# A change to a kernel

A Trainium2 kernel in raw Bass. Each change is traced through the code before it is run; then its result is given, and at the end why.

## The inputs

From the reference program:

~~~python
D_MODEL = 1024
BATCH = 1
SEQ = 512
DEPTH = 2
MIX_WIDTH = D_MODEL
ATTN_HEAD_DIM = 128
ATTN_HEADS = (MIX_WIDTH // 2) // ATTN_HEAD_DIM
ATTN_WIDTH = ATTN_HEADS * ATTN_HEAD_DIM
IDX_HEADS = 8
IDX_HEAD_DIM = 64
TOPK_MAX = 256
LRU_WIDTH = MIX_WIDTH - ATTN_WIDTH
LRU_BLOCKS = 8
LRU_BLOCK = LRU_WIDTH // LRU_BLOCKS
CONV_WIDTH = 4
LRU_C = 8.0
D_FF = 4 * D_MODEL
ROPE_THETA = 10000.0
Q_BLOCK = 128
LN_EPS = 1e-5
N_MOD = 6
SPLIT_SIZES = (ATTN_WIDTH, ATTN_WIDTH, ATTN_WIDTH,
               IDX_HEADS * IDX_HEAD_DIM, IDX_HEAD_DIM, IDX_HEADS,
               LRU_WIDTH, LRU_WIDTH)
IN_COLS = sum(SPLIT_SIZES)
kernel_name = "hymba_dsa_rglru_deepnorm_adaln"
~~~

The reference program's inputs, by name, type and shape:

~~~text
x: float32 [1, 512, 1024]
c: float32 [1, 1024]
positions: int32 [1, 512]
w_mod: float32 [2, 1024, 6144]
b_mod: float32 [2, 6144]
w_in: float32 [2, 1024, 3144]
conv_w: float32 [2, 4, 512]
conv_b: float32 [2, 512]
w_gate_a: float32 [2, 8, 64, 64]
b_gate_a: float32 [2, 512]
w_gate_x: float32 [2, 8, 64, 64]
b_gate_x: float32 [2, 512]
lru_lambda: float32 [2, 512]
g_attn_out: float32 [2, 512]
g_lru_out: float32 [2, 512]
w_out: float32 [2, 1024, 1024]
ln1_g: float32 [2, 1024]
ln1_b: float32 [2, 1024]
w_up: float32 [2, 1024, 4096]
w_down: float32 [2, 4096, 1024]
ln2_g: float32 [2, 1024]
ln2_b: float32 [2, 1024]
~~~

## The kernel

This version passes the check below. Parts that the changes do not touch are left out, as marked.

~~~python
import numpy as np
import concourse.bass as bass
from concourse import mybir
from contextlib import ExitStack
F32 = mybir.dt.float32
F32R = mybir.dt.float32r
I32 = mybir.dt.int32
ALU = mybir.AluOpType
ACT = mybir.ActivationFunctionType
AX_X = mybir.AxisListType.X
P = 128
DEPTH, D, T, DFF = 2, 1024, 512, 4096
DK = D // P
TT = T // P
HEADS, DH = 4, 128
IDX_HEADS, IDX_DH = 8, 64
# ... lines 17 to 19 left out
LT = LW // P
CONV = 4
LRU_C = 8.0
# ... lines 23 to 46 left out
VEC = {}
# ... lines 48 to 51 left out
    VEC[_name] = (_at, _n)
    _at += _n
NV = _at
# ... lines 55 to 57 left out
FIRST_STAGES = DK // 2
MOD_ROWS = LATE_PAIRS // 2
QUAD = 32
QUADS = P // QUAD
# ... lines 62 to 99 left out
def trunk_kernel(nc, A, out):
    ctx = ExitStack()
    with ctx:
        top = [(nc.sbuf_base + 63) // 64 * 64]
        def place(nbytes):
            at = top[0]
# ... lines 106 to 108 left out
        def sb(name, shape, dt=F32, at=None):
            n = 4 * int(np.prod(shape[1:]))
            return nc.alloc_sbuf_tensor_at(name, shape, dt, offset=place(n) if at is None else at)
        K2 = 4 * T
# ... lines 113 to 125 left out
        b_last = sb("b_last", [P, D], F32, a_at + 10 * K2)
        b_at = place(16 * K2)
        b_hi = sb("b_hi", [P, DK, T], F32R, b_at)
        b_lo = sb("b_lo", [P, DK, T], F32R, b_at + 8 * K2)
# ... lines 130 to 132 left out
        q = sb("q_rot", [P, HEADS, T], F32, b_at + 4 * K2)
        k = sb("k_rot", [P, HEADS, T], F32, b_at + 8 * K2)
        v = sb("v_tok", [P, TT, AW], F32, b_at + 12 * K2)
# ... lines 136 to 138 left out
        w_lo_at = place(8 * K2)
        w_lo = sb("w_lo", [P, PAIRS, 2, T], F32R, w_lo_at)
        kiwi_raw = sb("kiwi_raw", [P, DK, KIWI], F32, b_at + 12 * K2)
        kiwi_hi = sb("kiwi_hi", [P, DK, KIWI], F32R, b_at + 12 * K2 + 4 * DK * KIWI)
        kiwi_lo = sb("kiwi_lo", [P, DK, KIWI], F32R, b_at + 12 * K2 + 8 * DK * KIWI)
# ... lines 144 to 153 left out
        xc_at = place(4 * K2)
        xc = sb("xc", [P, LT, T], F32, xc_at)
        first_mod = [sb(f"first_mod{n}", [P, DK, 2 * P], F32, at) for n, at in enumerate(
            [mod_at, mod_at + 4 * K2, b_at + 8 * K2, b_at + 12 * K2, xr_at, xc_at, mod_at, mod_at + 4 * K2])]
        yg_at = place(4 * K2)
# ... lines 159 to 166 left out
        c_rows = sb("c_rows", [DK, P], F32, acc_at + 2 * K2)
        ln_s = sb("ln_s", [P, T], F32, acc_at)
        ln_q = sb("ln_q", [P, T], F32, acc_at + K2)
        causal = sb("causal", [P, TT * P])
        full_at = place(2 * K2)
        rel = sb("idx_rel", [P, 2, T], F32, full_at)
        probs_t = sb("probs_t", [P, 2, T], F32, full_at)
        full = sb("unsplit", [P, 2, T], F32, full_at)
        diag = sb("diag", [P, TT, P], F32, full_at)
        diag_l = sb("diag_lru", [P, TT, P], F32, yg_at)
        mod_rows = sb("mod_rows", [P, T], F32, yg_at + K2)
        at_full = sb("attn_full", [P, 2, T], F32, yg_at + 2 * K2)
        rope_at = place(4 * K2)
        ring = sb("turned_ring", [P, RING, T], F32, rope_at)
        relu = sb("ff_relu", [P, 2, T], F32, rope_at)
        ffsq = sb("ff_square", [P, 2, T], F32, rope_at + 2 * K2)
        attn_lo = sb("attn_lo", [P, HEADS, T], F32R, rope_at)
        pos = sb("positions_b", [P, T], I32, rope_at)
        turns_i = sb("turns_i", [P, T], I32, rope_at + K2)
        posf = sb("positions_f", [P, T], F32, rope_at + 2 * K2)
        stage = sb("vec_rows", [P, DEPTH, P], F32, full_at)
        blk = sb("gate_blocks", [P, 2, LT, P])
        vecs = sb("vecs", [P, DEPTH, P])
        vec = sb("vec", [P, NV])
        ident = sb("ident", [P, P])
        ones_d = sb("ones_d", [P, P])
        csil = sb("csil", [P, DK])
        csil_w = sb("csil_window", [P, DK, 2 * MOD_ROWS - 1])
# ... lines 195 to 206 left out
        spt = sb("spt", [P, 4, DEPTH, LT])
        negm, rsum, rinv = (small[:, n, :] for n in range(3))
        attn_ss, mix_var, mix_root = small[:, 3, 0:TT], small[:, 3, TT:TT + 2 * TT], stat[:, 4:6, :].rearrange("p a t -> p (a t)")
        banks = [ctx.enter_context(nc.psum_tensor(f"bank{b}", [P, T], F32)) for b in range(8)]
        def sem(name):
            return ctx.enter_context(nc.semaphore(name))
# ... lines 213 to 222 left out
        mod_used = sem("mod_used")
# ... lines 224 to 239 left out
        sq_ready = sem("squares_ready")
        ln_sq_s, ln_q_s, ln_s_s = sem("ln_squared"), sem("ln_q_added"), sem("ln_s_added")
        var_done, root_done = sem("var_done"), sem("root_done")
        diag_done = sem("diag_done")
# ... lines 244 to 250 stand in the diff
        p_pe, p_act, p_dve = sem("p_pe"), sem("p_act"), sem("p_dve")
        p_ang, p_sin = sem("p_angles"), sem("p_sines")
        y_turned = [sem(f"y_turned{b}") for b in range(8)]
        gb_in, y_centred, y_rooted, y_scaled, stored = (sem(n) for n in ("gb_in", "y_centred", "y_rooted", "y_scaled", "stored"))
# ... lines 255 to 261 left out
            def settle(self):
                if self.n:
                    self.eng.wait_ge(self.s, self.n)
# ... lines 265 to 269 left out
        def layers(eng, body):
            for l in range(DEPTH):
# ... lines 272 to 276 left out
        def vcol(name, j=0, n=1, src=vec):
            at, _ = VEC[name]
            return vec[:, at + j:at + j + n]
# ... lines 280 to 289 left out
        def pair_views(name, p):
# ... lines 291 to 293 left out
            for s in range(2):
                for head in range(2):
                    src = raw[:, p, s, :].rearrange("p (m head half d) -> p head m half d", m=4, head=2, half=2)[:, head]
                    hi, lo = (w[:, p, s, :].rearrange("p (m half head d) -> p head m half d", m=4, head=2, half=2)[:, head]
                              for w in (w_hi, w_lo))
                    pieces.append((src, hi, lo))
            return pieces
        block = ctx.enter_context(nc.Block())
        def load_first_mod(eng, s, half):
            col = half * D + s * 2 * P
            eng.dma_start(first_mod[2 * s + half][:, :, :], A["w_mod"][0, :, col:col + 2 * P]
                          .rearrange("(k p) n -> p k n", p=P)).then_inc(first_mod_in[2 * s + half], 16)
        @block.sync
        def _(sp):
            def load_pair(src, l, name, p, c=None):
                g = group_at(name, l, c)
                sp.wait_ge(lo_split, g * PAIRS + (p + 1))
                sp.sem_inc(loads_begun, 1)
                sp.dma_start(raw[:, p, :, :], src).then_inc(raw_in[p], 16)
            def load_in(l, name, p):
                load_pair(A["w_in"][l, 2 * p * P:(2 * p + 2) * P, COL[name]:COL[name] + T]
                          .rearrange("(k p) n -> p k n", p=P), l, name, p)
            for s in range(FIRST_STAGES):
# ... lines 317 to 322 stand in the diff
                    for p in range(PAIRS):
                        if l or name != "qi":
                            load_in(l, name, p)
                    if name == "qi":
                        sp.wait_ge(full_s[7], uses_before(7, "out13", l))
                        sp.wait_ge(mod_used, 4)
                        sp.sem_inc(loads_begun, 1)
                        sp.dma_start(kiwi_raw[:, :, :], A["w_in"][l, :, COL["kiwi"]:COL["kiwi"] + KIWI]
# ... lines 331 to 345 left out
                chunks(sp, l, chunk)
            layers(sp, layer)
            sp.wait_ge(full_s[7], uses_before(7, "up13", DEPTH - 1, NC - 1) + 1)
            for dst, name in ((g_last, "ln2_g"), (b_last, "ln2_b")):
                sp.dma_start(dst[:, :], A[name][DEPTH - 1:DEPTH, :].broadcast_to([P, D])).then_inc(gb_in, 16)
            def store(n, half):
                sp.dma_start(out[0, n * P:(n + 1) * P, half * T:(half + 1) * T],
                             ys[:, n, half * T:(half + 1) * T]).then_inc(stored, 16)
            for n in range(TT):
                sp.wait_ge(y_left, n + 1)
                store(n, 0)
                sp.wait_ge(y_right, n + 1)
                store(RIGHT_ORDER[n], 1)
            sp.wait_ge(stored, 16 * 2 * TT)
        @block.gpsimd
        def _(pool):
            gp = nc.gpsimd
            gp.memset(ident[:, :], 0.0).then_inc(p_const, 1)
            pool.wait_ge(p_const, 1)
            gp.affine_select(out=ident[:, :], in_=ident[:, :], compare_op=ALU.not_equal, fill=1.0, base=0,
                             pattern=[[-1, P]], channel_multiplier=1).then_inc(p_const, 1)
# ... lines 367 to 376 stand in the diff
            last_block = causal[:, (TT - 1) * P:]
            gp.affine_select(out=last_block, in_=last_block, compare_op=ALU.is_ge, fill=-BIG, base=0,
                             pattern=[[-1, P]], channel_multiplier=1).then_inc(p_const, 1)
            gp.memset(ones_d[:, :], 1.0 / D).then_inc(p_const, 1)
            gp.memset(blk[:, :, :, :], 0.0).then_inc(p_const, 1)
# ... lines 382 to 388 stand in the diff
                for g, name in enumerate(("w_gate_a", "w_gate_x")):
                    for par in range(2):
                        pool.dma_start(blk[64 * par:64 * par + 64, g, :, 64 * par:64 * par + 64],
                                       A[name][l, :, :, :].rearrange("(t two) c d -> two c t d", two=2)[par])\
# ... lines 393 to 402 left out
                for n in range(LATE_PAIRS):
                    pool.wait_ge(mod_used, l * MOD_PAIRS + (NEXT_PAIRS + n + 1 - MR))
# ... lines 405 to 412 left out
                def next_loads(c):
                    for n in range(2):
                        pool.wait_ge(mod_used, l * MOD_PAIRS + c * 2 + (NEXT_PAIRS + LATE_PAIRS + n + 1 - MR))
                        pool.dma_start(mod_raw[:, n, :, :], A["w_mod"][l + 1, :, bass.ds(c * T + 2 * n * P, 2 * P)]
                                       .rearrange("(k p) n -> p k n", p=P)).then_inc(mod_in[n], 16)
                def sums(at):
                    for m in range(1, DK - 1):
                        pool.wait_ge(ln_sq_s, at * DK + (m + 1))
                        if m > 1:
                            pool.wait_ge(ln_q_s, at * (DK - 2) + (1 + m))
                        gp.tensor_tensor(ln_q[:, :], ln_q[:, :], ln_sq[:, m % 2, :], ALU.add).then_inc(ln_q_s, 1)
                if l < DEPTH - 1:
                    next_loads(0)
                sums(l * 2)
                if l < DEPTH - 1:
# ... lines 428 to 436 left out
        def _(pe):
            mm = nc.tensor.matmul
            def turn(dst, src, idn):
                return nc.tensor.transpose(dst, src, idn)
# ... lines 441 to 450 stand in the diff
                    pe.wait_ge(first_rows_s, s)
                for half in range(2):
                    pe.wait_ge(first_mod_in[2 * s + half], 16)
                    for kk in range(DK):
                        at = kk % QUADS * QUAD
                        last = mm(banks[7][at:at + MOD_ROWS, half * 2 * P:(half + 1) * 2 * P],
                                  csil_w[:, kk, MOD_ROWS - 1:2 * MOD_ROWS - 1], first_mod[2 * s + half][:, kk, :],
                                  start=(half == 0 and kk < QUADS), stop=(half == 1 and kk >= DK - QUADS))
                    last.then_inc(mod_used, 1)
                pe.wait_ge(x_in[s], 16)
                for m in (2 * s, 2 * s + 1):
                    if s:
                        pe.wait_ge(x_scaled, m - 1)
                    for n in range(TT):
                        last = turn(banks[5 + m % 2][:, n * P:(n + 1) * P], xs[:, n, m * P:(m + 1) * P], ident[:, :])
                    last.then_inc(x_turned, 1)
            def first_cols(s):
                pe.wait_ge(first_rows_s, s + 1)
                for t in range(TT):
                    at = DK + s * TT + t
                    last = mm(banks[4][:, at:at + 1], first_rows[:, s % 2, t * P:(t + 1) * P], quad_rows[:, 0:1],
                              start=True, stop=True)
                last.then_inc(first_cols_s, 1)
            def summed_pair(col, tiles, count):
# ... lines 475 to 478 left out
                last.then_inc(mod_used, 1)
            def late_mod(l, n):
# ... lines 481 to 485 left out
                for kk in range(DK):
                    at = kk % QUADS * QUAD
                    o = banks[7][at:at + MOD_ROWS, n % 2 * 2 * P:(n % 2 + 1) * 2 * P]
                    last = mm(o, csil_w[:, kk, MOD_ROWS - 1 - row:2 * MOD_ROWS - 1 - row], mod_raw[:, n % MR, kk, :],
                              start=(n == 0 and kk < QUADS), stop=(n == LATE_PAIRS - 1 and kk >= DK - QUADS))
                last.then_inc(mod_used, 1)
# ... lines 492 to 564 left out
            def turn_left():
                for b in range(4):
                    pe.wait_ge(free_s[b], uses_before(b, f"down0{b}", DEPTH - 1, NC - 1) + 1)
                for n in range(TT):
                    turn_y(n, n, range(4)).then_inc(y_turned[n], 1)
            def last_norm(l, n):
                def add(col, src, first=False, stop=False):
                    for t in range(TT):
                        last = mm(banks[4][:, col + t:col + t + 1], src[:, t * P:(t + 1) * P], ones_d[:, 0:1],
# ... lines 574 to 593 left out
            def layer_norm(l, tail, n):
                def add(col, src, first=False, stop=False):
                    for t in range(TT):
                        last = mm(banks[4][:, col + t:col + t + 1], src[:, t * P:(t + 1) * P], ones_d[:, 0:1],
# ... lines 598 to 617 left out
            def layer(l):
# ... lines 619 to 621 left out
                    for t in range(TT):
                        last = mm(banks[7][:, t * MOD_ROWS:(t + 1) * MOD_ROWS], mod_rows[:, t * P:(t + 1) * P],
                                  quad_rows[:, :], start=True, stop=True)
                    last.then_inc(mods_turned, 1)
# ... lines 626 to 631 stand in the diff
                    pe.wait_ge(p_const, 9)
                    late_mod(l, 0)
                else:
                    group("qi", l, a_high, a_low, a_ready(l * 2 * DK), between={HALF: lambda: late_mod(l, 0)})
# ... lines 636 to 646 left out
                def turn_v(m):
                    def run():
                        pe.wait_ge(free_s[m], uses_before(m, f"v{m}", l) + 1)
                        pe.wait_ge(free_s[4], uses_before(4, f"vt{m}", l))
                        for n in range(TT):
                            last = turn(banks[4][:, n * P:(n + 1) * P], ring[:, ring_of("v", m), n * P:(n + 1) * P], ident[:, :])
                        last.then_inc(full_s[4], 1)
                    return run
                def turn_wi():
                    pe.wait_ge(free_s[4], uses_before(4, "kiwi", l) + 1)
                    pe.wait_ge(free_s[4], uses_before(4, "wi", l))
                    for n in range(TT):
                        last = turn(banks[4][:, n * IDX_HEADS:(n + 1) * IDX_HEADS],
                                    ring[64:64 + IDX_HEADS, ring_of("kiwi"), n * P:(n + 1) * P],
                                    ident[64:64 + IDX_HEADS, 64:64 + IDX_HEADS])
# ... lines 662 to 737 left out
                def turn_tile(i):
                    def run():
                        b = 5 + i % 2
                        pe.wait_ge(root_diag_s, l * TT + (i + 1))
                        pe.wait_ge(free_s[b], uses_before(b, f"at{i}", l))
# ... lines 743 to 755 left out
                def chunk(l, c, last):
# ... lines 757 to 759 left out
                    if l < DEPTH - 1:
# ... lines 761 to 764 left out
                    group("down1", l, b_high, b_low, nothing, c, spaced=last, between={HALF: turn_left} if last and l == DEPTH - 1 else None,
                          mods_before=l * (NC + 1) + c + 3 if l < DEPTH - 1 else None)
                chunks(pe, l, chunk)
                if l < DEPTH - 1:
# ... lines 769 to 773 left out
        def _(act):
            af = nc.scalar.activation
            act.dma_start(c_rows[:, :], A["c"].rearrange("b (t p) -> (b t) p", p=P)).then_inc(p_in_c, 16)
            for name, (at, n) in VEC.items():
                src = A[name]
                if name == "conv_w":
# ... lines 780 to 799 stand in the diff
                if p < PAIRS - 1:
                    act.wait_ge(pair_used, g * (PAIRS - 1) + (p + 1))
                elif name == "qi":
                    act.wait_ge(full_s[7], uses_before(7, "out13", l))
# ... lines 804 to 810 left out
                for src, hi, _ in pair_views(name, p):
                    last = af(hi, src, ACT.Copy)
                last.then_inc(hi_split, 1)
            def a_tile(l, blk, kk):
# ... lines 815 to 818 left out
                if kk:
                    af(full[:, kk % 2, :], x[:, kk, :], ACT.Identity, bias=b, scale=g)
                af(a_hi[:, kk, :], x[:, kk, :], ACT.Identity, bias=b, scale=g).then_inc(a_hi_s, 1)
            def first_stage(s):
                act.wait_ge(mod_used, 2 * s + 2)
                if s >= 2:
                    act.wait_ge(first_cols_s, s - 1)
                af(first_rows[:, s % 2, :], banks[7][:, :], ACT.Copy).then_inc(first_rows_s, 1)
                split_hi("qi", 0, s)
                act.wait_ge(first_gains, 2 * s + 2)
                for kk in (2 * s, 2 * s + 1):
                    src, g, b = banks[5 + kk % 2][:, :], gains[:, 0, kk:kk + 1], gains[:, 1, kk:kk + 1]
                    act.wait_ge(x_turned, kk + 1)
                    act.wait_ge(a_lo_s, kk + 1)
                    af(full[:, kk % 2, :], src, ACT.Identity, bias=b, scale=g)
                    af(a_hi[:, kk, :], src, ACT.Identity, bias=b, scale=g).then_inc(a_hi_s, 1)
                for kk in (2 * s, 2 * s + 1):
                    af(x[:, kk, :], banks[5 + kk % 2][:, :], ACT.Copy, scale=ALPHA).then_inc(x_scaled, 1)
            def scale_residual(blk):
                for kk in range(DK):
                    af(x[:, kk, :], x[:, kk, :], ACT.Identity, bias=gains[:, 4 * blk + 3, kk:kk + 1],
                       scale=gains[:, 4 * blk + 2, kk:kk + 1]).then_inc(x_scaled, 1)
# ... lines 841 to 852 left out
            def root(n):
                act.wait_ge(var_done, n)
                af(stat[:, 2, :], stat[:, 2, :], ACT.Sqrt).then_inc(root_done, 1)
            def layer(l):
# ... lines 857 to 862 stand in the diff
                                af(dst[:, :], ang[:, src, :], ACT.Sin).then_inc(p_sin, 1)
                else:
                    act.wait_ge(gains_ready, l * 2 + 1)
                    for kk in range(DK):
# ... lines 867 to 872 left out
                af(kiwi_hi[:, :, :], kiwi_raw[:, :, :], ACT.Copy).then_inc(kiwi_hi_s, 1)
# ... lines 874 to 888 left out
                def rope_tile(name, dst, m, scale=1.0):
                    r = ring_of(name, m)
                    act.wait_ge(full_s[m], uses_before(m, f"{name}{m}", l) + 1)
                    af(dst, banks[m][:, :], ACT.Copy, scale=scale)
                    ring_free(name, m)
                    af(ring[0:64, r, :], banks[m][64:P, :], ACT.Copy, scale=scale)
                    af(ring[64:P, r, :], banks[m][0:64, :], ACT.Copy, scale=scale).then_inc(free_s[m], 1)
# ... lines 896 to 903 left out
                af(ring[0:KIWI, ring_of("kiwi"), :], banks[4][0:KIWI, :], ACT.Copy)
                af(ring[0:32, ring_of("kiwi_swapped"), :], banks[4][32:64, :], ACT.Copy)
                af(ring[32:64, ring_of("kiwi_swapped"), :], banks[4][0:32, :], ACT.Copy).then_inc(free_s[4], 1)
                def xr_out():
                    for m in range(LT):
                        act.wait_ge(full_s[m], uses_before(m, f"xr{m}", l) + 1)
                        af(xr[:, m, CONV - 1:], banks[m][:, :], ACT.Copy).then_inc(free_s[m], 1)
# ... lines 911 to 921 left out
                af(wi[:, :, :].rearrange("p t h -> p (t h)"), banks[4][:, 0:TT * IDX_HEADS], ACT.Copy,
                   scale=IDX_HEADS ** -0.5).then_inc(free_s[4], 1)
# ... lines 924 to 933 left out
                def v_out_first():
                    for m in range(HEADS):
                        ring_free("v", m)
                        act.wait_ge(full_s[m], uses_before(m, f"v{m}", l) + 1)
                        af(ring[:, ring_of("v", m), :], banks[m][:, :], ACT.Copy).then_inc(free_s[m], 1)
                def vt_out(m):
                    act.wait_ge(full_s[4], uses_before(4, f"vt{m}", l) + 1)
                    af(v[:, :, m * DH:(m + 1) * DH], banks[4][:, :].rearrange("p (t d) -> p t d", t=TT),
                       ACT.Copy).then_inc(free_s[4], 1)
# ... lines 943 to 975 left out
                def decay(m):
                    act.wait_ge(free_s[4], uses_before(4, f"gr{m}", l) + 1)
                    af(lru_a[:, m, :], th[:, m, :], ACT.Exp, scale=neg_sp[:, m:m + 1]).then_inc(decay_done, 1)
                    act.wait_ge(decay_done, l * LT + (m + 1))
                    af(th[:, m, :], th[:, m, :], ACT.Tanh, scale=vcol("lru_lambda", m)).then_inc(lru_exp, 1)
# ... lines 981 to 989 left out
                def probs_turned(u):
# ... lines 991 to 1000 left out
                    af(probs_t[:, u % 2, 0:n], banks[b][:, 0:n], ACT.Copy).then_inc(free_s[b], 1)
# ... lines 1002 to 1027 left out
                def lru_high(m):
                    act.wait_ge(m_full, l * LT + (m + 2))
                    af(lru_hi[:, m, :], xc[:, m, :], ACT.Copy).then_inc(b_hi_s, 1)
                def attn_high(i):
                    b = 5 + i % 2
                    act.wait_ge(free_s[b], uses_before(b, f"at{i}", l) + 1)
                    af(attn_hi[:, :, i * P:(i + 1) * P], by_head(at_full[:, i % 2, :]), ACT.Copy).then_inc(b_hi_s, 1)
# ... lines 1035 to 1041 left out
                act.wait_ge(mod_used, l * MOD_PAIRS + (NEXT_PAIRS + LATE_PAIRS))
                af(mod_rows[:, :], banks[7][:, :], ACT.Copy).then_inc(mod_rows_s, 1)
# ... lines 1044 to 1060 left out
                def chunk(l, c, last):
                    def hidden(j):
                        def hi(t):
# ... lines 1064 to 1066 left out
                            af(b_hi[:, t, :], ffsq[:, t % 2, :], ACT.Copy).then_inc(b_hi_s, 1)
# ... lines 1068 to 1083 left out
                    else:
                        base = l * 2 + 1
                        slot(l, "down1", lambda: ln_squares(l, base, range(4), "down0", c), c)
                        if l < DEPTH - 1:
# ... lines 1088 to 1094 left out
            for n in RIGHT_ORDER:
                b = 4 + n
                act.wait_ge(y_turned[b], 1)
                af(banks[b][:, :], banks[b][:, :], ACT.Identity, bias=stat[:, 4, n:n + 1],
                   scale=stat[:, 3, n:n + 1]).then_inc(y_centred, 1)
        @block.vector
        def _(ve):
            v_ = nc.vector
            step = Chain(ve, dve_step)
            tt, ts, stt = v_.tensor_tensor, v_.tensor_scalar, v_.scalar_tensor_tensor
# ... lines 1105 to 1113 left out
            step(v_.memset(csil_w[:, :, :], 0.0))
            step(v_.memset(banks[7][:, :], 0.0))
            step.settle()
            ve.wait_ge(p_const, 2)
            step(tt(quad_rows[:, :], ident[:, 0:MOD_ROWS], ident[:, QUAD:QUAD + MOD_ROWS], ALU.add))
            for j in range(2, QUADS):
                step.settle()
                step(tt(quad_rows[:, :], quad_rows[:, :], ident[:, j * QUAD:j * QUAD + MOD_ROWS], ALU.add))
            step.settle()
            ve.wait_ge(p_sin, 1)
            tt(csil[:, :], csil[:, :], banks[4][:, 0:DK], ALU.mult).then_inc(p_dve, 1)
# ... lines 1125 to 1153 stand in the diff
                step.settle()
                fold_gains(0, modn[:, 0:DK], modn[:, DK:2 * DK], g_prev, b_prev)
            def fold_gains(blk, shift, scale, g, b):
                G, B, RG, RB = (gains[:, 4 * blk + n, :] for n in range(4))
                step(ts(RG, g, ALPHA, None, ALU.mult))
                step(ts(RB, b, ALPHA, None, ALU.mult))
                step(stt(G, scale, 1.0, g, ALU.add, ALU.mult))
                step(stt(B, scale, 1.0, b, ALU.add, ALU.mult))
                step.settle()
                tt(B, B, shift, ALU.add).then_inc(gains_ready, 1)
            def weigh(tiles):
                step(ts(tiles[:, 0, :], tiles[:, 0, :], csil_d[:, 0:1], None, ALU.mult))
                for kk in range(1, DK):
                    step.settle()
                    ins = stt(tiles[:, 0, :], tiles[:, kk, :], csil_d[:, kk:kk + 1], tiles[:, 0, :], ALU.mult, ALU.add)
# ... lines 1169 to 1172 left out
            def angles_turns():
                ve.wait_ge(p_in_pos, 32)
                step(v_.tensor_copy(posf[:, :], pos[:, :]))
                step.settle()
                for n in range(2):
                    step(ts(ang[:, n, :], posf[:, :], freq[:, n:n + 1], None, ALU.mult))
                step.settle()
                for n in range(2):
                    step(ts(ang[:, 2 + n, :], ang[:, n, :], 1.0 / (2 * np.pi), ROUND, ALU.mult, ALU.add))
                step.settle()
                for n in range(2):
                    step(ts(ang[:, 2 + n, :], ang[:, 2 + n, :], -ROUND, None, ALU.add))
            def angles_reduced():
                for part in TWO_PI:
                    step.settle()
                    for n in range(2):
                        step(stt(ang[:, n, :], ang[:, 2 + n, :], -part, ang[:, n, :], ALU.mult, ALU.add))
                step.settle()
                for n in range(2):
                    step(ts(ang[:, n, :], ang[:, n, :], PI_IN, -PI_IN, ALU.min, ALU.max))
                step.settle()
                for n in range(2):
                    step(stt(ang[:, 2 + n, :], ang[:, n, :], -1.0, ang[:, n, :], ALU.mult, ALU.min))
                step.settle()
                for n in range(2):
                    step(ts(ang[:, 2 + n, :], ang[:, 2 + n, :], float(np.pi / 2), None, ALU.add))
                step.settle()
                ve.sem_inc(p_ang, 1)
            def split_lo(name, l, p, c=None):
# ... lines 1202 to 1205 left out
                for src, hi, lo in pair_views(name, p):
                    last = tt(lo, src, hi.bitcast(F32), ALU.subtract)
                last.then_inc(lo_split, 1)
            def center(kk):
                step(tt(x[:, kk, :], x[:, kk, :], banks[5][:, :], ALU.subtract))
            def norm_tile(kk):
                step.settle()
                tt(x[:, kk, :], x[:, kk, :], banks[4][:, :], ALU.mult).then_inc(xn_ready, 1)
# ... lines 1214 to 1236 left out
            def a_lo_tile(l, blk, kk):
                ve.wait_ge(a_hi_s, l * 2 * DK + (blk * DK + kk + 1))
                tt(a_lo[:, kk, :], full[:, kk % 2, :], a_hi[:, kk, :].bitcast(F32), ALU.subtract).then_inc(a_lo_s, 1)
            def first_stage(s):
                at, _ = VEC["b_mod"]
                col = DK + s * TT
                ve.wait_ge(first_cols_s, s + 1)
                tt(gains[:, 1, 2 * s:2 * s + 2], banks[4][:, col:col + 2], vecs[:, 0, at + 2 * s:at + 2 * s + 2],
                   ALU.add).then_inc(first_gains, 1)
                stt(gains[:, 0, 2 * s:2 * s + 2], banks[4][:, col + 2:col + 4], 1.0,
                    vecs[:, 0, at + DK + 2 * s:at + DK + 2 * s + 2], ALU.add, ALU.add).then_inc(first_gains, 1)
# ... lines 1248 to 1250 left out
            def ln_stats(l, tail, n):
                ve.wait_ge(full_s[4], uses_before(4, "sums" + tail, l) + 1)
                v_.tensor_copy(stat[:, 0:2, :].rearrange("p a t -> p (a t)"), banks[4][:, 0:2 * TT]).then_inc(free_s[4], 1)
                ve.wait_ge(free_s[4], uses_before(4, "sums" + tail, l) + 1)
                step(tt(stat[:, 2, :], stat[:, 0, :], stat[:, 0, :], ALU.mult))
                step.settle()
                step(tt(stat[:, 2, :], stat[:, 1, :], stat[:, 2, :], ALU.subtract))
                step.settle()
                ts(stat[:, 2, :], stat[:, 2, :], 0.0, LN_EPS, ALU.max, ALU.add).then_inc(var_done, 1)
                ve.wait_ge(root_done, n)
                step(v_.reciprocal(stat[:, 3, :], stat[:, 2, :]))
                step.settle()
                stt(diag[:, :, :], ident[:, :].unsqueeze(1).broadcast_to([P, TT, P]), float(D),
# ... lines 1264 to 1268 left out
            def residual(l, name, m, gate, c=None):
                b = bank_set(name) + m % 4
                ve.wait_ge(full_s[b], uses_before(b, f"{name}{m % 4}", l, c) + 1)
                stt(x[:, m, :], banks[b][:, :], mods[:, gate * DK + m:gate * DK + m + 1], x[:, m, :],
                    ALU.mult, ALU.add).then_inc(free_s[b], 1)
            def ln_sum(l, name, m, c=None):
                b = bank_set(name) + m % 4
                ve.wait_ge(free_s[b], uses_before(b, f"{name}{m % 4}", l, c) + 1)
                if m == 0:
                    step(v_.tensor_copy(ln_s[:, :], x[:, 0, :]))
                else:
                    step.settle()
                    ins = tt(ln_s[:, :], ln_s[:, :], x[:, m, :], ALU.add)
# ... lines 1282 to 1293 left out
            def layer(l):
                if l == 0:
                    ve.wait_ge(p_act, 1)
                    first_stage(0)
                    angles_turns()
# ... lines 1299 to 1304 stand in the diff
                    ve.wait_ge(p_const, 9)
                    step.restart()
                else:
                    norms(l, 0, lambda n: split_lo("qi", l, n + 2), (3, 5))
                step(v_.memset(xr[:, :, 0:CONV - 1], 0.0))
                step(v_.tensor_copy(vec[:, :], vecs[:, l, 0:NV]))
                ve.wait_ge(kiwi_hi_s, l + 1)
                tt(kiwi_lo[:, :, :], kiwi_raw[:, :, :], kiwi_hi[:, :, :].bitcast(F32), ALU.subtract).then_inc(kiwi_lo_s, 1)
                step.settle()
                step(ts(neg_sp[:, :], vcol("lru_lambda", 0, LT), -1.0, None, ALU.mult))
                step.settle()
                ve.sem_inc(vec_ready, 1)
                def rope(name, m, dst, cos, sin):
                    swapped = ring[:, ring_of(name, m), :]
                    ve.wait_ge(free_s[m], uses_before(m, f"{name}{m}", l) + 1)
                    step(tt(swapped, swapped, sin[:, :], ALU.mult))
                    step(tt(dst, dst, cos[:, :], ALU.mult))
                    step.settle()
                    tt(dst, dst, swapped, ALU.add).then_inc(rope_done, 1)
# ... lines 1324 to 1329 left out
                step(tt(straight[0:64], straight[0:64], cos_i[0:64, :], ALU.mult))
                step(tt(swapped[0:64], swapped[0:64], sin_i[0:64, :], ALU.mult))
                step.settle()
                tt(ki_a[0:32, :], straight[0:32], swapped[0:32], ALU.add)
                tt(ki_b[32:64, :], straight[0:32], swapped[0:32], ALU.add)
                tt(ki_a[64:96, :], straight[32:64], swapped[32:64], ALU.subtract)
                tt(ki_b[96:P, :], straight[32:64], swapped[32:64], ALU.subtract).then_inc(rope_done, 1)
                def idx_add(i, heads):
                    if (i, heads[0]) == IDX[0]:
                        ve.wait_ge(free_s[4], uses_before(4, "wi", l) + 1)
                    for h in heads:
# ... lines 1341 to 1346 left out
                        stt(acc_of(i), rel[:, u % 2, 0:n], wi[:, i, h:h + 1],
# ... lines 1348 to 1350 left out
                def topk(upto):
                    for r in range(rounds[0], upto):
# ... lines 1353 to 1358 left out
                        step(v_.max(best[:, :], acc_of(i)))
                        step.settle()
                        step(v_.match_replace(acc_of(i), best[:, :], acc_of(i), TAKEN))
                        if r % per == per - 1:
                            step.settle()
                            ts(mask_of(i), acc_of(i), TAKEN, -MASKED, ALU.not_equal, ALU.mult).then_inc(mask_ready, 1)
                    rounds[0] = max(rounds[0], upto)
                def masks():
# ... lines 1367 to 1369 left out
                    ts(mask_0[:, :], causal[:, (TT - 1) * P:], -BIG, -MASKED, ALU.is_equal, ALU.mult).then_inc(mask_ready, 1)
                def conv(m):
# ... lines 1372 to 1374 left out
                    for j in range(CONV):
                        w = vcol("conv_w", j * LT + m)
                        src = xr[:, m, j:j + T]
# ... lines 1378 to 1408 left out
                def lru_input(m):
# ... lines 1410 to 1414 left out
                    stt(th[:, m, :], lru_a2[:, m, :], 1.0, th[:, m, :], ALU.add, ALU.mult).then_inc(lru_m, 1)
                def lru_scan(m):
# ... lines 1417 to 1421 left out
                    tt(xc[:, m, :], gi[:, m, :], yg[:, m, :], ALU.mult).then_inc(lru_out, 1)
# ... lines 1423 to 1437 left out
                def row_max(u):
# ... lines 1439 to 1441 left out
                    v_.reduce_max(negm[:, u:u + 1], banks[b][:, 0:(i + 1) * P], AX_X, negate=True).then_inc(attn_max, 1)
# ... lines 1443 to 1477 left out
                def token_diag(i):
                    if i >= 2:
                        ve.wait_ge(full_s[5 + i % 2], uses_before(5 + i % 2, f"at{i - 2}", l) + 1)
                    ts(root_diag[:, i % 2, :], ident[:, :], mix_root[:, TT + i:TT + i + 1], None, ALU.mult).then_inc(root_diag_s, 1)
                def lru_merge(m):
                    ve.wait_ge(full_s[4], uses_before(4, "lrb", l) + 1)
                    stt(xc[:, m, :], xc[:, m, :], vcol("g_lru_out", m), banks[4][:, :], ALU.mult, ALU.mult).then_inc(m_full, 1)
                def lru_low(m):
                    ve.wait_ge(b_hi_s, l * (5 * DK) + (m + 1))
                    tt(lru_lo[:, m, :], xc[:, m, :], lru_hi[:, m, :].bitcast(F32), ALU.subtract).then_inc(b_lo_s, 1)
                def attn_merge(i):
# ... lines 1489 to 1491 left out
                    ve.wait_ge(full_s[b], uses_before(b, f"at{i}", l) + 1)
# ... lines 1493 to 1528 left out
                def late_mods():
                    at, _ = VEC["b_mod"]
                    ve.wait_ge(mods_turned, l + 1)
                    tt(mods[:, MODS_NEXT:].rearrange("p (r t) -> p r t", t=TT),
                       banks[7][:, 0:MODS_LATE].rearrange("p (t r) -> p r t", t=TT),
                       vec[:, at + MODS_NEXT:at + 6 * DK].rearrange("p (r t) -> p r t", t=TT), ALU.add).then_inc(mods_out, 1)
# ... lines 1535 to 1552 left out
                def chunk(l, c, last):
                    def hidden(j):
                        b0 = l * (5 * DK) + c * DK + DK
                        def lo(t):
                            ve.wait_ge(b_hi_s, b0 + (t + 1))
                            tt(b_lo[:, t, :], ffsq[:, t % 2, :], b_hi[:, t, :].bitcast(F32), ALU.subtract).then_inc(b_lo_s, 1)
                        def run():
                            for m in range(4):
# ... lines 1561 to 1565 left out
                                tt(ffsq[:, t % 2, :], relu[:, t % 2, :], relu[:, t % 2, :], ALU.mult).then_inc(ff_sq, 1)
# ... lines 1567 to 1582 left out
                    def next_mods():
                        ve.wait_ge(mod_used, l * MOD_PAIRS + c * 2 + (NEXT_PAIRS + LATE_PAIRS + 2))
                        v_.tensor_copy(modn[:, bass.ds(c * TT, TT)], banks[7][:, 0:TT]).then_inc(mods_out, 1)
# ... lines 1586 to 1614 left out
            v_.tensor_copy(stat[:, 0:2, :].rearrange("p a t -> p (a t)"), banks[4][:, 0:2 * TT]).then_inc(free_s[4], 1)
# ... lines 1616 to 1620 left out
            ts(stat[:, 2, :], stat[:, 2, :], 0.0, LN_EPS, ALU.max, ALU.add).then_inc(var_done, 1)
# ... lines 1622 to 1625 left out
            def left_scale(n):
                step.settle()
                stt(ys[:, n, 0:T], banks[n][:, :], stat[:, 3, n:n + 1], b_last[:, 0:T], ALU.mult, ALU.add).then_inc(y_left, 1)
            def right_scale(k):
                n = RIGHT_ORDER[k]
                ve.wait_ge(y_centred, k + 1)
                tt(ys[:, n, T:2 * T], banks[4 + n][:, :], g_last[:, T:2 * T], ALU.mult).then_inc(y_scaled, 1)
# ... lines 1633 to 1636 left out
            stt(stat[:, 4, :], stat[:, 0, :], -1.0, stat[:, 3, :], ALU.mult, ALU.mult).then_inc(y_rooted, 1)
# ... lines 1638 to 1668 left out
~~~

## The check

Each version is built for the chip and then run in the instruction-level simulator with its race detector on. The run must end, and the outputs must be finite and agree with the reference within bounds. A version can fail by a data race, a semaphore race, a deadlock, NaN or inf, wrong values, a read of memory that it has not written, or a refusal by the build. The simulator fills memory that was never written with NaN and refuses most reads of bytes that still belong to an earlier tile. The race detector takes semaphore waits and drains, with what follows from them, as order. Queue order serves between TensorE's matmuls and transposes, except in the row-tile case below; on another engine it does not order a compute instruction's write after an earlier compute instruction's read, whatever the distance. It also counts as data races, when nothing orders them, two engines on one PSUM bank and 32-partition quadrant, reads included; two matmuls from different row tiles of one tiling mode into one bank and quadrant; and two Pool instructions in which different Q7 cores both read or both write the same 16 partitions, the cores being counted from each operand's start partition. A wait on an engine's compute instruction covers its earlier compute instructions. Most reads of SBUF or PSUM bytes last written under another tensor's name are refused, padding included.

## Change 1, to the kernel above

~~~diff
--- before.py
+++ after.py
@@ -244,7 +244,7 @@
         loads_begun, turns_begun = sem("loads_begun"), sem("turns_begun")
         gains_ready, vec_ready = sem("gains_ready"), sem("vec_ready")
         dve_step = sem("dve_step")
-        p_in_c, p_in_small, p_in_pos, p_const = sem("p_in_c"), sem("p_in_small"), sem("p_in_pos"), sem("p_const")
+        p_in_c, p_in_b, p_b, p_in_small, p_in_pos, p_const = sem("p_in_c"), sem("p_in_b_mod"), sem("p_b_mod_turned"), sem("p_in_small"), sem("p_in_pos"), sem("p_const")
         x_in = [sem(f"x_in{s}") for s in range(FIRST_STAGES)]
         p_c, x_turned = sem("p_c_turned"), sem("x_turned")
         first_rows_s, first_cols_s, first_gains = sem("first_rows_out"), sem("first_cols_turned"), sem("first_gains")
@@ -317,6 +317,9 @@
                 if s == FIRST_STAGES - 1:
                     sp.wait_ge(mod_used, 1)
                 load_first_mod(sp, s, 0)
+                if s == FIRST_STAGES - 1:
+                    sp.wait_ge(mod_used, 2)
+                load_first_mod(sp, s, 1)
                 load_in(0, "qi", s)
             def layer(l):
                 for name in PRE[:6]:
@@ -367,10 +370,7 @@
             def load_stage(s):
                 pool.dma_start(xs[:, :, s * 2 * P:(s + 1) * 2 * P], A["x"][0, :, s * 2 * P:(s + 1) * 2 * P]
                                .rearrange("(n p) d -> p n d", p=P)).then_inc(x_in[s], 16)
-                if s == FIRST_STAGES - 1:
-                    pool.wait_ge(mod_used, 2)
-                load_first_mod(pool, s, 1)
-            for s in range(FIRST_STAGES - 1):
+            for s in range(FIRST_STAGES):
                 load_stage(s)
             gp.memset(causal[:, :], 0.0).then_inc(p_const, 1)
             pool.wait_ge(p_const, 3)
@@ -382,7 +382,6 @@
             gp.memset(ki_a[:, :], 0.0).then_inc(p_const, 1)
             gp.memset(ki_b[:, :], 0.0).then_inc(p_const, 1)
             gp.memset(eps[:, :], LN_EPS).then_inc(p_const, 1)
-            load_stage(FIRST_STAGES - 1)
             pool.wait_ge(p_const, 9)
             def layer(l):
                 pool.wait_ge(full_s[7], uses_before(7, "out13", l))
@@ -441,10 +440,13 @@
             pe.wait_ge(p_const, 2)
             pe.wait_ge(p_in_c, 16)
             turn(banks[4][:, 0:DK], c_rows[:, :], ident[0:DK, 0:DK]).then_inc(p_c, 1)
-            pe.wait_ge(p_in_small, 16 * len(VEC))
-            for l in range(DEPTH):
-                last = turn(banks[0][:, l * P:l * P + NV], stage[0:NV, l, :], ident[0:NV, 0:NV])
-            last.then_inc(p_pe, 1)
+            pe.wait_ge(p_in_b, 16)
+            turn(banks[1][:, 0:6 * DK], stage[0:6 * DK, 0, :], ident[0:6 * DK, 0:6 * DK]).then_inc(p_b, 1)
+            def turn_vectors():
+                pe.wait_ge(p_in_small, 16 * (len(VEC) - 1))
+                for l in range(DEPTH):
+                    last = turn(banks[0][:, l * P:l * P + NV], stage[0:NV, l, :], ident[0:NV, 0:NV])
+                last.then_inc(p_pe, 1)
             def first_strips(s):
                 pe.wait_ge(p_dve, 2)
                 if s:
@@ -626,6 +628,8 @@
                 if l == 0:
                     first_strips(0)
                     first_cols(0)
+                    turn_vectors()
+                    pe.wait_ge(p_act, 2)
                     group("qi", l, a_high, a_low, a_ready(l * 2 * DK), between={
                         at: (lambda f, s: lambda: f(s))(f, s) for s in range(1, FIRST_STAGES)
                         for at, f in ((8 * s - 8, first_strips), (8 * s - 6, first_cols))})
@@ -780,20 +784,25 @@
                     src = src.rearrange("l j (t p) -> (j t) l p", p=P)
                 else:
                     src = src.rearrange("l (t p) -> t l p", p=P)
-                act.dma_start(stage[at:at + n, :, :], src).then_inc(p_in_small, 16)
+                act.dma_start(stage[at:at + n, :, :], src).then_inc(p_in_b if name == "b_mod" else p_in_small, 16)
             act.dma_start(pos[:, :], A["positions"][0:1, :].broadcast_to([P, T])).then_inc(p_in_pos, 16)
             act.dma_start(freq[:, :], A["freq"]).then_inc(p_in_pos, 16)
             act.wait_ge(p_c, 1)
             af(csil[:, :], banks[4][:, 0:DK], ACT.Sigmoid).then_inc(p_sin, 1)
-            act.wait_ge(p_pe, 1)
-            for l in range(DEPTH):
-                last = af(vecs[:, l, 0:NV], banks[0][:, l * P:l * P + NV], ACT.Copy)
-            last.then_inc(p_act, 1)
-            act.wait_ge(p_act, 1)
-            at, n = VEC["lru_lambda"]
-            af(spt[:, 0, :, :], vecs[:, :, at:at + n], ACT.Abs).then_inc(p_sin, 1)
-            act.wait_ge(p_sin, 2)
-            af(spt[:, 0, :, :], spt[:, 0, :, :], ACT.Exp, scale=-1.0).then_inc(p_sin, 1)
+            act.wait_ge(p_b, 1)
+            af(vecs[:, 0, 0:6 * DK], banks[1][:, 0:6 * DK], ACT.Copy).then_inc(p_act, 1)
+            def vectors_out():
+                act.wait_ge(p_pe, 1)
+                act.wait_ge(first_gains, 2)
+                for l in range(DEPTH):
+                    last = af(vecs[:, l, 0:NV], banks[0][:, l * P:l * P + NV], ACT.Copy)
+                last.then_inc(p_act, 1)
+            def lambdas():
+                act.wait_ge(p_act, 2)
+                at, n = VEC["lru_lambda"]
+                af(spt[:, 0, :, :], vecs[:, :, at:at + n], ACT.Abs).then_inc(p_sin, 1)
+                act.wait_ge(p_sin, 2)
+                af(spt[:, 0, :, :], spt[:, 0, :, :], ACT.Exp, scale=-1.0).then_inc(p_sin, 1)
             def split_hi(name, l, p, c=None):
                 g = group_at(name, l, c)
                 act.wait_ge(raw_in[p], 16 * (g + 1))
@@ -857,6 +866,10 @@
                 if l == 0:
                     for s in range(FIRST_STAGES):
                         first_stage(s)
+                        if s == 0:
+                            vectors_out()
+                        if s == 1:
+                            lambdas()
                         if s == 2:
                             act.wait_ge(p_ang, 1)
                             for dst, src in ((sin_m, 0), (sin_i, 1), (cos_m, 2), (cos_i, 3)):
@@ -1125,29 +1138,30 @@
             ve.wait_ge(p_dve, 1)
             v_.tensor_copy(csil_w[:, :, MOD_ROWS - 1], csil[:, :]).then_inc(p_dve, 1)
             step(ts(csil_d[:, :], csil[:, :], float(D), None, ALU.mult))
-            ve.wait_ge(p_sin, 3)
-            e, z, z2, s_ = (spt[:, n, :, :] for n in range(4))
-            at, n = VEC["lru_lambda"]
-            lam = vecs[:, :, at:at + n]
-            step(ts(z, e, 2.0, None, ALU.add))
-            step.settle()
-            step(v_.reciprocal(z, z))
-            step.settle()
-            step(tt(z, z, e, ALU.mult))
-            step.settle()
-            step(tt(z2, z, z, ALU.mult))
-            step.settle()
-            step(ts(s_, z2, 1.0 / 17, None, ALU.mult))
-            for odd in range(15, 1, -2):
-                step.settle()
-                step(stt(s_, s_, 1.0 / odd, z2, ALU.add, ALU.mult))
-            step.settle()
-            step(stt(s_, s_, 1.0, z, ALU.add, ALU.mult))
-            step(ts(lam, lam, -1.0, 0.0, ALU.mult, ALU.max))
-            step.settle()
-            step(stt(lam, s_, 2.0, lam, ALU.mult, ALU.add))
-            step.settle()
-            step(ts(lam, lam, LRU_C, None, ALU.mult))
+            def lambdas():
+                ve.wait_ge(p_sin, 3)
+                e, z, z2, s_ = (spt[:, n, :, :] for n in range(4))
+                at, n = VEC["lru_lambda"]
+                lam = vecs[:, :, at:at + n]
+                step(ts(z, e, 2.0, None, ALU.add))
+                step.settle()
+                step(v_.reciprocal(z, z))
+                step.settle()
+                step(tt(z, z, e, ALU.mult))
+                step.settle()
+                step(tt(z2, z, z, ALU.mult))
+                step.settle()
+                step(ts(s_, z2, 1.0 / 17, None, ALU.mult))
+                for odd in range(15, 1, -2):
+                    step.settle()
+                    step(stt(s_, s_, 1.0 / odd, z2, ALU.add, ALU.mult))
+                step.settle()
+                step(stt(s_, s_, 1.0, z, ALU.add, ALU.mult))
+                step(ts(lam, lam, -1.0, 0.0, ALU.mult, ALU.max))
+                step.settle()
+                step(stt(lam, s_, 2.0, lam, ALU.mult, ALU.add))
+                step.settle()
+                step(ts(lam, lam, LRU_C, None, ALU.mult))
             def next_gains(l_next, g_prev, b_prev):
                 at, _ = VEC["b_mod"]
                 step(tt(modn[:, :], modn[:, :], vecs[:, l_next, at:at + MODS_NEXT], ALU.add))
@@ -1299,6 +1313,7 @@
                     first_stage(1)
                     angles_reduced()
                     first_stage(2)
+                    lambdas()
                     first_stage(3)
                     ve.sem_inc(mods_out, 1)
                     ve.sem_inc(gains_ready, 1)
~~~

### Trace

1. The hunks, in order.
- Semaphores: `p_in_b` and `p_b` are added.
- SP: `load_first_mod(sp, s, 1)` is issued here, with a `mod_used` wait of 2 at s=3.
- Pool: the half-1 loads leave; all four x stages load before the `causal` memset, and the late `load_stage` goes.
- PE: `b_mod` rows of `stage` are turned into bank 1 (`p_b`); the whole `stage` turn becomes `turn_vectors()`, waiting for `len(VEC) - 1` small DMAs.
- PE layer 0: `turn_vectors()` and a wait on `p_act` 2 come after `first_cols(0)`.
- ACT: the `b_mod` DMA increments `p_in_b`; bank 1 is copied to `vecs[:, 0, 0:48]` (`p_act` 1); the full copy becomes `vectors_out()` (`p_act` 2), then `lambdas()`.
- ACT layer 0: `vectors_out()` after stage 0, `lambdas()` after stage 1.
- DVE: the softplus block becomes `lambdas()`, called after `first_stage(2)`.

2. Semaphores and SP. Each new semaphore has one producer: the `b_mod` DMA gives 16 to `p_in_b`, one transpose gives 1 to `p_b`. `p_in_small` reaches 16·(len(VEC)−1), exactly what `turn_vectors` asks. On SP at s=3, `first_mod[6]` sits at `mod_at` over `first_mod[0]`, and `first_mod[7]` at `mod_at + 4 * K2` over `first_mod[1]`. `mod_used` 1 and 2 come from the last matmul of halves 0 and 1 of `first_strips(0)`. Both reuses are covered. Of SP's loads, the strips at s=0 need only ones issued earlier, so no cycle appears there.

3. Pool. `xs` receives four disjoint column ranges, each with its own `x_in[s]`. PE waits `pe.wait_ge(x_in[s], 16)` before turning. The placement of `xs` is left out, so what else lies there is not decided here. The `p_const` increments keep their order and their total of 9.

4. The early transpose. `turn(banks[1][:, 0:6 * DK], stage[0:6 * DK, 0, :], ident[...])` reads 48 partitions starting at 0, fp32, into a 48-column PSUM output; `ident` is covered by `p_const` 2. It needs `b_mod` at row 0 of the table; the table's lines are left out. ACT copies bank 1 after `p_b` 1 and DVE waits `p_act` 1 before `first_stage(0)`, which reads columns 0:2 and 8:10. That path closes.

5. The second writing of `vecs`. `vectors_out` rewrites all of `vecs`, including the columns DVE reads. Is DVE's stage-0 read ordered before? `act.wait_ge(first_gains, 2)` covers both reads of stage 0. Is the stage-1 read ordered after? DVE waits `first_cols_s` 2, PE's `first_cols(1)` waits `first_rows_s` 2, and that comes from ACT's `first_stage(1)`, behind `vectors_out` on ACT. A wait on a compute instruction covers the earlier compute instructions of its engine, so it closes.

6. Banks 0 and 1. `turn_vectors` writes bank 0 at columns 0:NV and 128:128+NV. ACT reads it after `p_pe` 1. The `qi` group may write banks 0 and 1 only after `pe.wait_ge(p_act, 2)`, which covers both ACT reads. As for a cycle: `p_act` 2 needs ACT's `first_stage(0)`, which needs `mod_used` 2, `first_cols(0)` and `x_turned` 2. All these are issued on PE before the wait, so the wait does not depend on the group.

7. DVE `lambdas`. ACT's Abs and Exp give `p_sin` 2 and 3 before any Sin, since `lambdas()` on ACT follows stage 1 and the sines follow stage 2. DVE waits 3 before reading `e`, which also covers ACT's reads and writes of `vecs`. Inside, each dependent step has its `settle`. The last `step(ts(lam, ...))` has no settle of its own; the later `tensor_copy(vec, vecs[:, l, 0:NV])` follows `first_stage(3)` and `step.restart()`. The body of `restart` and the tail of `first_stage` are left out, so this point is not closed by a printed line. No failure is shown there either.

8. The moved read of `stage`. Where does `stage` live?
`stage = sb("vec_rows", [P, DEPTH, P], F32, full_at)` takes 2·128·4 = 1024 bytes per partition from `full_at`.
`full = sb("unsplit", [P, 2, T], F32, full_at)` takes 4096 bytes from the same address, and `full[:, 0, :]` is its first 2048 bytes. So a write of `full[:, 0, :]` covers all of `stage`.
Before the change ACT stood at `act.wait_ge(p_pe, 1)` ahead of every layer instruction, so the turn was finished before any `full` write. That wait has now moved into `vectors_out()`, behind `first_stage(0)`.

9. Is the first `full` write still ordered after PE's read? ACT's `first_stage(0)` at kk=0 passes these waits (`pair_used` 1 in `split_hi`, supplied beforehand, aside), then runs `af(full[:, kk % 2, :], src, ...)`:
- `mod_used` 2: the last matmul of half 1 in `first_strips(0)`;
- `raw_in` inside `split_hi`: an SP load;
- `first_gains` 2: DVE after `first_cols_s` 1, from `first_cols(0)`;
- `x_turned` 1: the first turn of `first_strips(0)`;
- `a_lo_s` 1.
PE's program order is `first_strips(0)`, `first_cols(0)`, `turn_vectors()`. Every PE increment in this list belongs to an instruction before `turn_vectors`. A wait on a compute instruction covers the earlier compute instructions of its engine, not later ones. The transposes increment only `p_pe`, which ACT first awaits in `vectors_out()`.

10. Could `a_lo_s` 1 carry the order? The tile increment for kk=0 waits for `a_hi_s` 1, which ACT produces only after this write, so the needed count must be supplied beforehand; its source is left out. DVE's printed path into `first_stage(0)` waits `p_act` 1, and in the new code that follows `p_b`, not `p_pe`. The change adds no increment of `a_lo_s` after `turn_vectors`. The printed lines show no edge.

11. The DMA side has the same hole. The other vector rows are written into `stage` by DMAs with `p_in_small`, awaited only by PE in `turn_vectors`. ACT issues them but does not wait for them before writing `full[:, 0, :]`. The Trainium skill's DMA page says that the full semaphore increment is what shows the data has landed; issue from ACT's queue is no such order. On partitions 0 to NV−1 this DMA write and ACT's write are also unordered.

12. Which symptom comes first? PE reaches `turn_vectors` straight after `first_cols(0)`, while ACT still needs the two DVE gain instructions. The read therefore probably comes earlier in time and holds the right values, and ACT's overwrite follows with no wait between. The detector counts that as a read and write of the same bytes that nothing orders. If ACT came first, PE would read bytes last written under `full`'s name; that is the less likely schedule.

13. Weighing. Steps 2 to 6 close on their printed waits, but for the placement of `xs` in step 3 and the row of `b_mod` in step 4, whose lines are left out, and step 7 leaves one order to unseen lines. The fault of steps 8 to 11 follows from printed addresses and waits: the turn of `stage` was moved past ACT's first use of `full`, and the `p_pe` wait that kept them apart moved with it. The forecast is a data race on the bytes at `full_at`, between ACT's write of `full[:, 0, :]` in stage 0 and PE's transposes of `stage` or the small-vector DMAs. A refused read of foreign bytes is the second possibility.

Verdict before the run: it fails with a data race (chance of passing: 5 in 100).

### Result

The version read memory that it had not written, or went out of bounds.

~~~text
RuntimeError: Attempt to read data for sbuf tensor unsplit_110 (id: 67) accessed memory that's potentially conflicting with
  - vec_rows_122 (line 111, 
~~~

## Trying a fix

Step 11 found it: the cut message has a read of `unsplit`, 110, meet `vec_rows`, 122, likely a small-vector DMA landing after ACT's write. ACT's stage-0 write needs `p_pe` 1, which covers those DMAs and step 9's PE reads and takes no new space.

~~~diff
--- before.py
+++ after.py
@@ -836,4 +836,6 @@
                 split_hi("qi", 0, s)
                 act.wait_ge(first_gains, 2 * s + 2)
+                if s == 0:
+                    act.wait_ge(p_pe, 1)
                 for kk in (2 * s, 2 * s + 1):
                     src, g, b = banks[5 + kk % 2][:, :], gains[:, 0, kk:kk + 1], gains[:, 1, kk:kk + 1]
~~~

PE reaches `p_pe` 1 after all `p_in_small` DMAs and both transposes, so `stage` is dead before ACT writes `full`. No cycle arises: `turn_vectors()` needs nothing of ACT beyond what precedes the new wait. The early `b_mod` path and first strips remain. The remaining risk is a hidden second fault, likely in the unseen placement of `xs` or body of `restart`; both seem less likely than a pass. Chance of passing: 85 in 100.

The patched version passed the check.

The run confirms that the added wait is enough for this check; the patched version was not run on a chip. It cures the fault by ordering, and the bytes stay shared. It gives up an overlap: in stage 0 the writes of `full` and `a_hi` now wait for the small vectors. In stage 0, of the vector loads, the strips, `first_rows` and the gains still wait for that of `b_mod` alone. Bytes for `stage` apart from `full` would be another repair. The `p_pe` wait in `vectors_out()` is now redundant.

## Why change 1 failed

The rule comes from the check: most reads of bytes last written under another tensor's name are refused. Before the change `act.wait_ge(p_pe, 1)` stood ahead of ACT's layer work and covered both the small DMAs and the turn of `stage`. A chip would be harmed if a small DMA landed between ACT's write of `full` and DVE's read of it, likely in `a_lo_tile`, whose call in stage 0 is left out. It would also be harmed if ACT's write came before PE's transposes, which would then turn bytes of `full` into `vecs`.

The trace in hindsight. Steps 8 to 11 found the real cause; the forecast failed in steps 12 and 13. Step 12 says "The read therefore probably comes earlier in time and holds the right values". It weighed PE's position in program order against two DVE instructions, as if the small DMAs had already landed. But `turn_vectors` first waits `pe.wait_ge(p_in_small, 16 * (len(VEC) - 1))`, and nothing on ACT's path to `full` waited for that. Step 11 had said as much, but step 12 did not follow those late writes to the next read of `full`, likely the subtraction in `a_lo_tile`. If a small DMA landed after ACT's write, PE's transposes, which wait for it, came after that write too, so the schedule that step 12 calls less likely is the one that ran. Step 11 is too wide in one point: it counts partitions 0 to NV−1, but ACT's `p_b` wait already orders the `b_mod` DMA, and with it rows 0 to 47, before the write of `full`.

Step 12 considered only PE reading `full`'s bytes as `stage`; the message shows the opposite direction. Step 13 then ranked the refusal second. The missing order could be seen in the printed code; which symptom the simulator meets first depends on DMA timing, which the printed lines do not fix.

In the patched version the second pairing, PE's read of `stage` against ACT's write of `full`, is ordered by the same `p_pe` wait.

To carry over. When a change moves a wait that separated two tensors at one address, check that every pending write and read of the old tensor, its in-flight DMAs included, is ordered before the first write of the new one. Then follow a late write of the old tensor to the next read of the new one. The name check can refuse that read before a race is reported.
